# A change to a kernel

A Trainium2 kernel in raw Bass. Each change is traced through the code before it is run; then its result is given, and at the end why.

## The inputs

From the reference program:

~~~python
D_MODEL = 1024
BATCH = 1
SEQ = 256
DEPTH = 2
DEC_BATCH = 1
DEC_SEQ = 32
PAST_LEN = 512
CHUNK = 64
N_A = DEPTH // 2
N_B = DEPTH - N_A
HEAD_DIM = 64
N_HEADS = D_MODEL // HEAD_DIM
DECAY_LORA = 64
AAA_LORA = 64
GATE_LORA = 128
N_GROUPS = 4
EXP_PER_GROUP = 4
N_EXPERTS = N_GROUPS * EXP_PER_GROUP
EXP_HIDDEN = 256
TOP_K_INNER = 2
Q_BLOCK = 128
FORGET_BIAS = 2.0
ALPHA = (2.0 * DEPTH) ** 0.25
BETA = (8.0 * DEPTH) ** -0.25
LN_EPS = 1e-5
GN_EPS = 64e-5
F32 = jnp.float32
kernel_name = 'yoco_rwkv7_fox_hmoe_step'
~~~

The reference program's inputs, by name, type and shape:

~~~text
x_prompt: float32 [1, 256, 1024]
x_sample: float32 [1, 32, 1024]
state_shift: float32 [1, 1, 1024]
state_wkv: float32 [1, 1, 16, 64, 64]
cache_k: float32 [1, 512, 16, 64]
cache_v: float32 [1, 512, 16, 64]
cache_logf: float32 [1, 512, 16]
c_prompt: float32 [1, 1024]
c_sample: float32 [1, 1024]
ada_w: float32 [2, 1024, 6144]
ada_b: float32 [2, 6144]
ln_g: float32 [2, 2, 1024]
ln_b: float32 [2, 2, 1024]
a_mu: float32 [1, 6, 1024]
a_w_rkv: float32 [1, 3, 1024, 1024]
a_w0: float32 [1, 1024]
a_w1: float32 [1, 1024, 64]
a_w2: float32 [1, 64, 1024]
a_a0: float32 [1, 1024]
a_a1: float32 [1, 1024, 64]
a_a2: float32 [1, 64, 1024]
a_g1: float32 [1, 1024, 128]
a_g2: float32 [1, 128, 1024]
a_k_k: float32 [1, 1024]
a_k_a: float32 [1, 1024]
a_r_k: float32 [1, 16, 64]
a_lnx_g: float32 [1, 1024]
a_lnx_b: float32 [1, 1024]
a_w_o: float32 [1, 1024, 1024]
kv_w: float32 [1024, 2048]
f_w: float32 [1024, 16]
f_b: float32 [16]
b_wq: float32 [1, 1024, 1024]
b_wo: float32 [1, 1024, 1024]
rg_w: float32 [2, 1024, 4]
rg_b: float32 [2, 4]
re_w: float32 [2, 1024, 16]
re_b: float32 [2, 16]
exp_wg: float32 [2, 16, 1024, 256]
exp_wu: float32 [2, 16, 1024, 256]
exp_wd: float32 [2, 16, 256, 1024]
~~~

## The kernel

This version passes the check below. Parts that the changes do not touch are left out, as marked.

~~~python
from contextlib import ExitStack
import concourse.bass as bass
import numpy as np
from concourse import mybir
F32 = mybir.dt.float32
I32 = mybir.dt.int32
ALU = mybir.AluOpType
ACT = mybir.ActivationFunctionType
AX = mybir.AxisListType.X
P = 128
D, KT = 1024, 8
TP, TS = 256, 32
T = TP + TS
NTT = 3
TOK = (128, 128, 32)
# ... lines 16 to 18 left out
NG, EPG, NE = 4, 4, 16
FH = 256
C = 64
TROWS = 384
JMAX = 8
NO_ROW = 4000
BIG = 1e30
AHEAD = 1
OWN = 5
ALPHA = 4.0 ** 0.25
DECAY = float(np.exp(-0.5))
LN_EPS, GN_EPS = 1e-5, 64e-5
ACOL = KT * T
GC = 2 * T
# ... lines 33 to 39 stand in the diff
ADA_TURN = 4
ADA_TURNS = ADA_SLOTS // ADA_TURN
ADA_BANK, COL_BANK = (4, 7, 7, 6, 7, 7), (6, 7, 7, 6, 7, 7)
MIXES = (0, 3, 1, 4, 2, 5)
H0 = KT
VEC = {n: i * KT for i, n in enumerate(
# ... lines 46 to 57 left out
CO_SMALL = CO_HST + KT * P
CO_SEL = CO_SMALL + 4 + 16 + 16 + 16 + 8 + 4
NCONST = CO_SEL + C + NTT + 1
class Chain:
    def __init__(self, eng, sem):
        self.eng, self.sem, self.base, self.k, self.turn, self.per = eng, sem, 0, 0, None, 0
    def did(self, ins):
        self.k += 1
        return ins.then_inc(self.sem, 1)
    def settle(self):
        at = self.base + self.k
        self.eng.wait_ge(self.sem, at if self.turn is None else self.turn * self.per + at)
    def link(self, ins):
        self.did(ins)
        self.settle()
# ... lines 73 to 75 left out
        self.base, self.k, self.turn, self.per = self.base + self.k, 0, turn, per
    def leave(self, turns):
        assert self.k == self.per, (self.k, self.per)
        self.base, self.k, self.turn = self.base + turns * self.per, 0, None
# ... lines 80 to 109 left out
        self.at = {}
# ... lines 111 to 126 left out
def wkv_before():
    before, last = {}, {}
    for job, b0 in BANK.items():
        banks = range(b0, b0 + (2 if job[:-1] == "KR" else 1))
        before[job] = sorted({last[b] for b in banks if b in last})
# ... lines 132 to 165 left out
def att_before():
    before, last = {}, {}
    for job, b0 in ABANK.items():
        banks = range(b0, b0 + (2 if job[:-1] in ("S", "SS", "ST") else 1))
        before[job] = sorted({last[b] for b in banks if b in last})
# ... lines 171 to 174 left out
def build(nc, I, O):
    ctx = ExitStack()
    with ctx:
        def sb(name, shape, dt=F32):
            return ctx.enter_context(nc.sbuf_tensor(name, shape, dt))
        def sem(name):
            return ctx.enter_context(nc.semaphore(name))
        con = sb("con", [P, NCONST])
        vec = sb("vec", [P, NVEC])
        mod = sb("mod", [P, 192])
        csil = sb("csil", [P, 32 * KT])
        csig = sb("csig", [P, 2 * KT])
        small = sb("small", [P, 8])
        ring = sb("ring", [P, 2 * WCOL])
# ... lines 189 to 196 stand in the diff
        omka = sb("omka", [P, KT])
        fold = sb("fold", [P, 4 * 2 * KT])
        lnw = sb("lnw", [P, 3 * T])
        VAL = sb("VAL", [P, NTT * NE * 3])
        ARENA = 17 * ACOL
        arena = sb("arena", [P, ARENA])
        ps = ctx.enter_context(nc.psum_tensor("ps", [P, 8, 512], F32))
        ps2 = ps[:].rearrange("p b n -> p (b n)")
        hbuf = [nc.dram_tensor(f"hbuf{i}", (2 * T, 512), F32, kind="Internal").ap() for i in range(2)]
        zbuf = [nc.dram_tensor(f"zbuf{i}", (4 * T, 512), F32, kind="Internal").ap() for i in range(2)]
        tbl = [nc.dram_tensor(f"tbl{i}", (NE * TROWS, 8), I32, kind="Internal").ap() for i in range(2)]
        def cut(a, n):
            assert a + n <= ARENA, (a, n, ARENA)
            return arena[:, a:a + n]
# ... lines 211 to 217 left out
        def co(name, rows=P, cols=P):
            return con[0:rows, CONST[name]:CONST[name] + cols]
        ident, ones = co("ident"), co("ones")
        hselT = con[0:16, CO_HST:CO_HST + KT * P].rearrange("p (k m) -> p k m", k=KT)
        cs = CO_SMALL
# ... lines 223 to 229 stand in the diff
            return vec[:, VEC[name] + k:VEC[name] + k + 1]
        def m(layer, comp, k, stream):
            c = (layer * 48 + comp * 8 + k) * 2 + stream
# ... lines 233 to 245 left out
        at = [10 * ACOL]
        def take(n):
            at[0] += n
            return cut(at[0] - n, n)
# ... lines 250 to 279 left out
        at = [7 * ACOL]
# ... lines 281 to 293 left out
        ER0 = ARENA - 512 - (NSLOT - 1) * ECOL
        er = [cut(ARENA - 512 - (s + 1) * ECOL, ECOL) for s in range(NSLOT - 1)] + [ring[:, 0:ECOL]]
        assert ER0 >= 6 * ACOL and ARENA - 512 - ECOL >= 14 * ACOL
        fw = er[0][:, WCOL:WCOL + KT * 80]
# ... lines 298 to 308 stand in the diff
        RT = take(16 * NTT * 16).rearrange("p (a b) -> p a b", a=16)
        JT = take(8 * JMAX * 16).rearrange("p (a b) -> p a b", a=8)
        LG = take(NTT * 20).rearrange("p (i n) -> p i n", i=NTT)
        lgf = take(T)[0:20]
        assert at[0] <= ER0
        at = [2 * ACOL]
        zin = take(6 * D).rearrange("p (i r d) -> p i r d", i=3, r=2)
        at = [ACOL]
        SEL = [take(NTT * 4 * C) for _ in range(2)]
        at = [ACOL]
        xselJ, yselJ = ([take(512) for _ in range(2)] for _ in range(2))
# ... lines 320 to 327 left out
        names = """consts_in x_in lora_in rw_in wready0 wready1
# ... lines 329 to 331 left out
            st_in st_out
            wkv_mm wkv_dve wkv_act wkv_pool
# ... lines 334 to 341 stand in the diff
        s = {n: sem(n) for n in names}
        ONE_AHEAD = """ada_t y_dve o_dn o_free o_ydve""".split()
        block = ctx.enter_context(nc.Block())
# ... lines 345 to 350 stand in the diff
            return n, before
        @block.sync
        def _(sp):
            sp.dma_start(vec[:], I["vecs"]).then_inc(s["consts_in"], 16)
            sp.dma_start(con[:], I["consts"]).then_inc(s["consts_in"], 16)
            sp.dma_start(small[:], I["small"]).then_inc(s["consts_in"], 16)
            sp.dma_start(act_flat(A_X), I["x"]).then_inc(s["x_in"], 16)
            def weights(slot, j):
                sp.dma_start(wslot[j].rearrange("p k n -> p (k n)"),
                             I["w"][bass.ds(slot, 1)].rearrange("a p n -> p (a n)")).then_inc(wready[j], 16)
# ... lines 361 to 363 left out
            def ada_weights(turn, j):
                sp.dma_start(ada_buf(turn, j), I["w"][turn * ADA_TURN + j]).then_inc(s[f"ada_in{j}"], 16)
# ... lines 366 to 369 left out
            sp.dma_start(lw, I["lora"]).then_inc(s["lora_in"], 16)
# ... lines 371 to 378 left out
            sp.wait_ge(s["ada_done"], 3 * ADA_TURN)
            half(3, 0)
# ... lines 381 to 389 stand in the diff
                    .then_inc(s[f"e_in{e % NSLOT}"], 16)
            def down_dma(e, layer):
                sp.dma_start(er[e % NSLOT][:, WCOL:ECOL], I["experts"][e + layer * NE][:, WCOL:ECOL])\
                    .then_inc(s[f"e_dn{e % NSLOT}"], 16)
            def moe_loads(layer):
                sp.dma_start(rw[:], I["rw"][layer]).then_inc(s["rw_in"], 16)
                for e in range(NSLOT):
# ... lines 397 to 403 left out
                        sp.wait_ge(s["att_act"], AACT_TURN.all)
                    if e == NSLOT - 1:
# ... lines 406 to 425 stand in the diff
            half(4, 0)
            sp.wait_ge(s["o_over"], 2)
# ... lines 428 to 449 left out
        def _(pe):
            mm = nc.tensor.matmul
            def tr(out, in_, n):
                return nc.tensor.transpose(out, in_, ident[0:n, 0:n])
# ... lines 454 to 497 left out
            def lora(n):
# ... lines 499 to 509 left out
                w, rows = LORA2[n]
# ... lines 511 to 541 left out
            HALF = (slice(0, 64), slice(64, 128))
# ... lines 543 to 700 left out
            def moe(layer):
# ... lines 702 to 720 left out
                for i, n in enumerate(TOK):
                    o = ps[:, 0, i * 16:(i + 1) * 16]
                    for i2 in range(i):
                        mm(o, ones, mask[:, i2, :], start=i2 == 0, stop=False)
# ... lines 725 to 740 stand in the diff
                    last = mm(ps[:, 7, 448:464], ones[0:n, :], mask[0:n, i, :], start=i == 0, stop=i == 2)
                last.then_inc(s["cnt_mm"], 1)
                tables(1)
                def rows_in(x, b):
# ... lines 745 to 755 stand in the diff
                    return tr(ps[:, 2 + b, 256:256 + P], hid[b], P)
                def down(slot, b):
                    for f in range(2):
                        for n in range(2):
# ... lines 760 to 793 stand in the diff
                    with pe.Fori(0, np_) as j:
                        n = base + j
                        for b in range(2):
                            pe.wait_ge(s[f"o_gath{b}"], n * 16 + 16 * (layer + 1))
                            rows_in(xselJ[b], b).then_inc(s["o_xt_mm"], 1)
# ... lines 799 to 805 stand in the diff
                        pe.wait_ge(s["y_dve"], (layer + 1) * NE + AHEAD)
# ... lines 807 to 812 stand in the diff
                    c = layer * KT + k
                    if k % 4 == 0:
# ... lines 815 to 949 left out
        def _(dve):
            V = nc.vector
            ch = Chain(dve, s["dve_ch"])
            did, settle, link = ch.did, ch.settle, ch.link
# ... lines 954 to 1045 left out
            def wkv(job):
# ... lines 1047 to 1069 left out
                elif name in ("D", "E16", "E32"):
                    made("L")
                    out, mask = {"D": ("Da", "d16"), "E16": ("E16", "e16"), "E32": ("E32", "e32")}[name]
                    ins = V.tensor_tensor(B[out], bank("L"), chunk_mask(mask), ALU.mult)
# ... lines 1074 to 1085 left out
                elif name in ("vX2", "vX4", "vX8"):
                    made(name[1:])
                    ins = V.tensor_tensor(B["X"], B["X"], bank(name[1:]), ALU.add)
                elif name == "vX16":
                    made("X16")
                    ins = V.tensor_tensor(B["X"], B["X"], bank("X16"), ALU.subtract)
                elif name == "vX32":
                    made("X32")
                    ins = V.tensor_tensor(B["XT"], B["XT"], bank("X32"), ALU.subtract)
                elif name in ("KQ", "RK"):
# ... lines 1096 to 1099 left out
                    ins = V.tensor_tensor(B[name], both[:, :, a, :], chunk_mask(mask), ALU.mult)
                elif name == "vRB":
                    made("RB")
                    ins = V.tensor_tensor(B["RB"], bank("RB"), chunk_mask("nupi64"), ALU.mult)
                elif name == "Sa":
                    made("G")
                    ins = V.tensor_tensor(state_out(i), state_in(i), bank("G"), ALU.add)
                else:
# ... lines 1108 to 1114 left out
                    ins = V.tensor_tensor(state_out(i), src, bc(B["el"], 2, [P, KT, 64]), ALU.mult)
# ... lines 1116 to 1157 left out
            def residual(n, layer, comp, tiles, freed, first):
                Z = acts(ZB[n])
# ... lines 1160 to 1202 left out
            def moe(layer):
# ... lines 1204 to 1214 left out
                def b3(x, n):
                    return bc(x, 2, [P, NTT, n])
# ... lines 1217 to 1222 left out
                gmax, gsum, gp, vm, m1, m2, dm, e2, w1, w2_ = (col(15, j) for j in range(10))
                gsel, eq4, ex = row(0, NG), row(1, NG), row(2, NG)
                em, eq, oh1, oh2, pen = row(3, NE), row(4, NE), row(5, NE), row(6, NE), row(7, NG)
# ... lines 1226 to 1244 left out
                link(V.reciprocal(gp, gsum))
                link(V.tensor_scalar(w1, e2, 1.0, None, ALU.add))
                link(V.reciprocal(w1, w1))
# ... lines 1248 to 1258 stand in the diff
                                            ALU.add, ALU.mult))
                def select(g):
                    if 4 * layer + g >= 2:
                        dve.wait_ge(s["sel_mm"], 4 * layer + g - 1)
                    n4 = [P, NTT, 4, C]
                    V.tensor_tensor(SEL[g % 2].rearrange("p (i e j) -> p i e j", i=NTT, e=4),
                                    place[:, :, 4 * g:4 * g + 4].unsqueeze(3).to_broadcast(n4),
                                    slots1.unsqueeze(1).unsqueeze(1).to_broadcast(n4), ALU.is_equal)\
# ... lines 1267 to 1276 stand in the diff
                select(0)
                select(1)
                table(0)
                select(2)
                table(1)
                select(3)
                link(V.tensor_tensor(posE, place, bc(cE, 1, [P, NTT, NE]), ALU.add))
                dve.wait_ge(s["cnt_mm"], layer + 1)
# ... lines 1285 to 1287 left out
                if layer:
                    dve.wait_ge(s["tbl_scat"], 96)
# ... lines 1290 to 1296 left out
                dve.sem_inc(s["ent_ready"], 1)
# ... lines 1298 to 1324 left out
                dve.sem_inc(s["jobs_ready"], 1)
# ... lines 1326 to 1329 left out
                def weighted(b, y, w):
                    return V.tensor_scalar(y, ps[:, 4 + b, :], w.bitcast(F32), None, ALU.mult)
                n0 = layer * NE
                def step_u(e):
                    dve.wait_ge(s["silu_done"], n0 + e + 1)
                    hidden(e % 2).then_inc(s["hid_ready"], 1)
# ... lines 1336 to 1354 stand in the diff
                        n = base + j
                        for b in range(2):
                            dve.wait_ge(s["o_silu"], n * 2 + b + 1)
                            hidden(b).then_inc(s["o_hid"], 1)
                        for b in range(2):
                            dve.wait_ge(s["o_ht_mm"], n * 2 + b + 1)
                            hidden_turned(b).then_inc(s["o_ht"], 1)
# ... lines 1362 to 1368 stand in the diff
                    dve.wait_ge(s[f"z_in{h}"], 48 * (layer + 1))
                    did(V.tensor_tensor(zin[:, 0:2, 0, c], zin[:, 0:2, 0, c], zin[:, 0:2, 1, c], ALU.add))
                    did(V.tensor_tensor(zin[0:TS, 2, 0, c], zin[0:TS, 2, 0, c], zin[0:TS, 2, 1, c], ALU.add))
# ... lines 1372 to 1458 left out
        def _(act):
            Ac = nc.scalar.activation
            ch = Chain(act, s["act_ch"])
            did, settle, link = ch.did, ch.settle, ch.link
# ... lines 1463 to 1488 left out
            def lora_evac(n):
                f, rows = ((ACT.Tanh, 64), (ACT.Copy, 64), (ACT.Sigmoid, P))[n]
# ... lines 1491 to 1560 left out
            for k in range(KT):
                r = acts(A_XX)[:, k, :]
                Ac(r, r, ACT.Exp, scale=-0.5).then_inc(s["gn_rstd"], 1)
            def layer_norm(n):
# ... lines 1565 to 1571 left out
                Ac(lnmu, ps[:, 4, 0:T], ACT.Copy).then_inc(s["ln_mu"], 1)
# ... lines 1573 to 1583 left out
                           bias=folded(layer, 1, k, 0)).then_inc(s["h_ready"], 1)
            def moe(layer):
# ... lines 1586 to 1620 stand in the diff
                    with act.Fori(0, np_) as j:
# ... lines 1622 to 1640 stand in the diff
            def between(k):
                if k == 2:
# ... lines 1643 to 1721 left out
        def _(pool):
            Pl = nc.gpsimd
# ... lines 1724 to 1734 left out
            def wkv(job):
# ... lines 1736 to 1740 left out
                elif name == "kx":
                    pool.wait_ge(s["wkv_dve"], DVE_TURN.after(i, "bx"))
                    ins = Pl.tensor_tensor(B["kx"][:, :, 0:n], acts(A_K)[:, :, t0:t0 + n], B["kx"][:, :, 0:n], ALU.mult)
                elif name == "rx":
                    pool.wait_ge(s["wkv_act"], ACT_TURN.after(i, "e3"))
                    ins = Pl.tensor_tensor(B["rx"][:, :, 0:n], acts(A_R)[:, :, t0:t0 + n], B["rx"][:, :, 0:n], ALU.mult)
                else:
                    pool.wait_ge(s["wkv_dve"], DVE_TURN.after(i, "D"))
                    ins = Pl.tensor_tensor(B["X"], B["Da"], bc64(con[:, CHUNK["id64"]:CHUNK["id64"] + 64]), ALU.add)
# ... lines 1750 to 1760 left out
            def layer_norm(n):
                Z, Q, layer = acts(ZB[n]), acts(SQB[n]), n // 2
                total, x, ready, done = (zsum_, Z, "z_ready", "ln_sum") if n % 2 else (ssum, Q, "ln_sq", "ln_ssum")
# ... lines 1764 to 1769 left out
                for k in range(OWN, KT):
                    Pl.tensor_tensor(Z[:, k, :], Z[:, k, :], lnmu, ALU.subtract).then_inc(s["ln_cent"], 1)
# ... lines 1772 to 1780 left out
            def moe(layer):
                def places():
                    pool.wait_ge(s["tbl_fill"], 48)
                    pool.wait_ge(s["ent_ready"], layer + 1)
                    for r in range(2):
                        for i, n in enumerate(TOK):
                            Pl.indirect_dma_start(out=tbl[layer],
                                                  out_offset=bass.IndirectOffsetOnAxis(
                                                      ap=SLOT[0:n, 3 * r + i:3 * r + i + 1], axis=0),
# ... lines 1790 to 1853 stand in the diff
            layer_norm(0)
            moe(0)
            Pl.dma_start(fw, I["fw"]).then_inc(s["fw_in"], 16)
            layer_norm(1)
            pool.wait_ge(s["ada_done"], 4 * ADA_TURN)
            Pl.dma_start(clf[0:16, :], I["clf"]).then_inc(s["attn_small"], 16)
            for g in range(NGRP):
                if g >= 2:
                    pool.wait_ge(s["att_mm"], APE_TURN.after(g - 2, "SO"))
                for dst, src in ((CK, "ck"), (CV, "cv")):
                    Pl.dma_start(dst[g % 2], I[src][g]).then_inc(s[f"g_in{g % 2}"], 16)
# ... lines 1865 to 1867 left out
def kernel(x_prompt, x_sample, state_shift, state_wkv, cache_k, cache_v, cache_logf, c_prompt,
# ... lines 1869 to 1873 left out
    np_ = lambda a: np.asarray(a)
# ... lines 1875 to 1882 left out
    rows = [np_(a_mu)[0, i] for i in range(6)] + [np_(a)[0] for a in (a_w0, a_a0, a_k_k, a_k_a)]
# ... lines 1884 to 1886 left out
    cols = [fm(r).reshape(P, KT) for r in rows]
# ... lines 1888 to 1900 left out
    cols = lambda a: np_(a).reshape(2, NE, D, 2, 1, P)
# ... lines 1902 to 1906 left out
    small = np.zeros((P, 8), np.float32)
# ... lines 1908 to 1933 left out
    con = np.zeros((P, NCONST), np.float32)
# ... lines 1935 to 1941 left out
    for n, c in CHUNK.items():
        con[:, c:c + 64] = np.concatenate([chunk[n]] * 2)
    con[:, CO_SCAN:CO_SCAN + T] = np.arange(T) % C != 0
    con[0:16, CO_HST:CO_HST + KT * P] = hs.transpose(2, 1, 0).reshape(16, KT * P)
    tail = [4 - np.arange(4), 16 - np.arange(16), np.arange(16) * TROWS, np.arange(16), np.arange(8),
# ... lines 1947 to 1954 stand in the diff
    for k in range(2):
        for h in range(2):
            ent[:, :, k, 4 * h] = 2 * tok + h
            ent[:, :, k, 4 * h + 1] = 2 * (tok + k * T) + h
    A["ent"] = ent.reshape(P, NTT * 16)
# ... lines 1960 to 1964 left out
    arrays, I = {}, {}
    for n, a in A.items():
# ... lines 1967 to 1970 left out
        I[n] = nc.dram_tensor("in_" + n, a.shape, mybir.dt.from_np(a.dtype), kind="ExternalInput").ap()
# ... lines 1972 to 1986 left out
~~~

## The check

Each version is built for the chip and then run in the instruction-level simulator with its race detector on. The run must end, and the outputs must be finite and agree with the reference within bounds. A version can fail by a data race, a semaphore race, a deadlock, NaN or inf, wrong values, a read of memory that it has not written, or a refusal by the build. The simulator fills memory that was never written with NaN and refuses most reads of bytes that still belong to an earlier tile.

## Change 1, to the kernel above

~~~diff
--- before.py
+++ after.py
@@ -33,7 +33,7 @@
 NGRP = 4
 WCOL = KT * 512
 ECOL = KT * 512 + 2 * D
-NSLOT, NROW = 5, 4
+NSLOT, NPAIR = 5, 8
 JSLOT = (1, 2)
 USES = [len(range(s, NE, NSLOT)) for s in range(NSLOT)]
 ADA_SLOTS = 24
@@ -189,8 +189,8 @@
         rw = sb("rw", [P, KT * 20])
         ENT = sb("ENT", [P, NTT * 2 * 8], I32)
         SLOT = sb("SLOT", [P, NTT * 2], I32)
-        TBL = sb("TBL", [P, NE * 4], I32)
-        IDXJ = [sb(f"IDXJ{b}", [P, 4], I32) for b in range(2)]
+        TBL = sb("TBL", [P, NPAIR * 4], I32)
+        IDXJ, IDXS = ([sb(f"IDX{x}{b}", [P, 4], I32) for b in range(2)] for x in "JS")
         JI = [sb(f"JI{i}", [1, 28], I32) for i in range(2)]
         rn = sb("rn", [16, T])
         shrow = sb("shrow", [P, 2 * KT])
@@ -223,7 +223,7 @@
         c4, c16 = con[:, cs:cs + 4], con[:, cs + 4:cs + 20]
         cE, c15 = con[:, cs + 20:cs + 36], con[:, cs + 36:cs + 52]
         c8 = con[:, cs + 52:cs + 60]
-        slots1, tok2 = con[:, CO_SEL:CO_SEL + C], con[:, CO_SEL + C:CO_SEL + C + NTT]
+        slots1, tok1 = con[:, CO_SEL:CO_SEL + C], con[:, CO_SEL + C:CO_SEL + C + NTT]
         norow = con[:, CO_SEL + C + NTT:CO_SEL + C + NTT + 1]
         eps_ln, eps_gn = con[:, cs + 60:cs + 61], con[:, cs + 61:cs + 62]
         def v(name, k):
@@ -298,11 +298,11 @@
         ewgu = [e[:, 0:WCOL].rearrange("p (k n) -> p k n", k=KT) for e in er]
         ewd = [e[:, WCOL:ECOL].rearrange("p (f n) -> p f n", f=2) for e in er]
         at = [2 * ACOL]
-        xselT = [take(512) for _ in range(2)]
         at_rows = at[0]
         htok = take(3 * D).rearrange("p (i d) -> p i d", i=3)
-        xsel = [cut(at_rows + n * 512, 512) for n in range(NROW)]
-        ysel = [take(512) for _ in range(NROW)]
+        xsel = [cut(at_rows + n * D, D) for n in range(2)]
+        xselT = [cut(at_rows + 2 * D, D), take(D)]
+        ysel = [take(D) for _ in range(2)]
         hsil, hid, hidT = ([take(P) for _ in range(2)] for _ in range(3))
         assert at[0] <= 5 * ACOL
         at = [5 * ACOL]
@@ -334,8 +334,8 @@
             gn_mean gn_cent gn_sq gn_var gn_rstd yo_ready
             z_ready ln_sum ln_ssum ln_cent ln_sq ln_mean ln_mu ln_m2 ln_var ln_inv ln_rstd u_ready x_ready hs_ready
             lg_mm lg_act lg_t ht_mm ht_evac hbuf_out rt_exp_in rt_exp_out mask_ready pos_mm
-            jobs_ready ent_ready tbl_fill tbl_scat sel_ready sel_mm tbl_ready cnt_mm e_in0 e_in1 e_in2 e_in3 e_in4 e_dn0 e_dn1 e_dn2 e_dn3 e_dn4 gath0 gath1 gath2 gath3 xt_mm gu_mm silu_done
-            xt_act hid_ready ht2_mm ht2_ready dn_mm y_dve z_scat0 z_scat1 z_scat2 z_scat3 o_in0 o_in1 oidx o_gath0 o_gath1 o_xt_mm o_xta o_gu o_silu o_hid o_ht_mm o_ht o_dn
+            jobs_ready ent_ready tbl_fill tbl_scat sel_ready sel_mm tbl_ready cnt_mm e_in0 e_in1 e_in2 e_in3 e_in4 e_dn0 e_dn1 e_dn2 e_dn3 e_dn4 gath0 gath1 xt_mm gu_mm silu_done
+            xt_act hid_ready ht2_mm ht2_ready dn_mm y_dve z_scat0 z_scat1 o_in0 o_in1 o_in2 o_in3 oidx o_idx o_gath0 o_gath1 o_xt_mm o_xta o_gu o_silu o_hid o_ht_mm o_ht o_dn
             o_ydve o_scat o_over z_in0 z_in1 zsum zt_mm zt_free
             fw_in attn_small f_mm f_act f_neg f_scan nf_ready kv_out logf_out g_in0 g_in1 att_mm att_dve att_act
             out_done o_free passed dve_ch act_ch pool_ch""".split()
@@ -345,6 +345,13 @@
         wready = [s["wready0"], s["wready1"]]
         def constant(eng):
             eng.sem_inc(s["passed"], 1)
+        def hrows(layer):
+            return hbuf[layer].rearrange("(t h) d -> t (h d)", h=2)
+        def rows_back(eng, layer, h):
+            zr = zbuf[layer].rearrange("(r t h) d -> t r h d", r=2, h=2)
+            for i, n in enumerate(TOK):
+                eng.dma_start(zin[0:n, i, :, h * 512:(h + 1) * 512], zr[i * P:i * P + n, :, h, :])\
+                    .then_inc(s[f"z_in{h}"], 16)
         def further(eng, layer):
             n = eng.value_load(JI[layer][0:1, 24:25], min_val=0, max_val=JMAX // 2)
             before = eng.value_load(JI[0][0:1, 24:25], min_val=0, max_val=JMAX // 2) if layer else 0
@@ -381,9 +388,9 @@
             sp.wait_ge(s["prod_ready"], 1)
             sp.wait_ge(s["st_out"], 32)
             half(3, 1)
-            def expert_dma(slot, e, layer, wsem):
-                sp.dma_start(er[slot],
-                             I["experts"][bass.ds(e + layer * NE, 1)].rearrange("a p n -> p (a n)"))\
+            def expert_dma(slot, e, layer, cols, wsem):
+                sp.dma_start(er[slot][:, cols],
+                             I["experts"][bass.ds(e + layer * NE, 1)].rearrange("a p n -> p (a n)")[:, cols])\
                     .then_inc(wsem, 16)
             def gate_up_dma(e, layer):
                 sp.dma_start(er[e % NSLOT][:, 0:WCOL], I["experts"][e + layer * NE][:, 0:WCOL])\
@@ -406,20 +413,38 @@
                         sp.wait_ge(s["tile_done"], 32 * (layer + 1))
                     gate_up_dma(e, layer)
                     down_dma(e, layer)
-                for e in range(NSLOT, NE):
-                    sp.wait_ge(s["gu_mm"], layer * NE + e - NSLOT + 1)
-                    gate_up_dma(e, layer)
-                    sp.wait_ge(s["dn_mm"], layer * NE + e - NSLOT + 1)
-                    down_dma(e, layer)
+                for i, n in enumerate(TOK):
+                    sp.wait_ge(s["ht_evac"], 6 * layer + 2 * i + 2)
+                    sp.dma_start(hrows(layer)[i * P:i * P + n, :], htok[0:n, i, :]).then_inc(s["hbuf_out"], 16)
+                for e in range(NE - NSLOT):
+                    sp.wait_ge(s["gu_mm"], layer * NE + e + 1)
+                    gate_up_dma(e + NSLOT, layer)
+                    if e % 2:
+                        sp.wait_ge(s["dn_mm"], layer * NPAIR + e // 2 + 1)
+                        for e2 in (e - 1, e):
+                            down_dma(e2 + NSLOT, layer)
+                sp.wait_ge(s["dn_mm"], layer * NPAIR + (NE - NSLOT) // 2 + 1)
+                down_dma(NE - 1, layer)
                 sp.wait_ge(s["jobs_ready"], layer + 1)
                 np_, before = further(sp, layer)
                 with sp.If(np_ > 0):
                     with sp.Fori(0, np_) as j:
                         sp.wait_ge(s["o_dn"], (before + j) * 2 + AHEAD)
+                        ej = []
                         for b in range(2):
-                            sp.wait_ge(s["dn_mm"], layer * NE + JSLOT[b] + NSLOT * (USES[JSLOT[b]] - 1) + 1)
-                            ej = sp.value_load(JI[layer][0:1, bass.ds(j * 2 + b, 1)], min_val=0, max_val=NE - 1)
-                            expert_dma(JSLOT[b], ej, layer, s[f"o_in{b}"])
+                            last = JSLOT[b] + NSLOT * (USES[JSLOT[b]] - 1)
+                            sp.wait_ge(s["gu_mm"], layer * NE + last + 1)
+                            ej.append(sp.value_load(JI[layer][0:1, bass.ds(j * 2 + b, 1)], min_val=0, max_val=NE - 1))
+                            expert_dma(JSLOT[b], ej[b], layer, slice(0, WCOL), s[f"o_in{b}"])
+                        for b in range(2):
+                            last = JSLOT[b] + NSLOT * (USES[JSLOT[b]] - 1)
+                            sp.wait_ge(s["dn_mm"], layer * NPAIR + last // 2 + 1)
+                            expert_dma(JSLOT[b], ej[b], layer, slice(WCOL, ECOL), s[f"o_in{b + 2}"])
+                    sp.wait_ge(s["o_free"], np_ + before + AHEAD)
+                    constant(sp)
+                for i in range(2):
+                    sp.wait_ge(s[f"z_scat{i}"], 16 * (layer + 1) * NPAIR // 2)
+                rows_back(sp, layer, 1)
             moe_loads(0)
             for h in range(2):
                 sp.wait_ge(s[f"z_in{h}"], 48)
@@ -725,16 +750,15 @@
                     last = mm(o, co("up")[0:n, :], mask[0:n, i, :], start=i == 0, stop=True)
                 last.then_inc(s["pos_mm"], 1)
                 pe.wait_ge(s["ht_evac"], 6 * (layer + 1))
-                val = VAL[:].rearrange("p (i e c) -> p i e c", i=NTT, e=NE)
                 def tables(g):
                     pe.wait_ge(s["sel_ready"], 4 * layer + g + 1)
-                    sel = SEL[g % 2].rearrange("p (i e j) -> p i e j", i=NTT, e=4)
-                    for e4 in range(4):
-                        e = 4 * g + e4
+                    for q in range(2):
+                        pair = 2 * g + q
                         for i, n in enumerate(TOK):
-                            for r in HALF:
-                                last = mm(ps[r, 6 + g % 2, 4 * e:4 * e + 3], sel[0:n, i, e4, :],
-                                          val[0:n, i, e, :], start=i == 0, stop=i == 2)
+                            at = (i * 4 + 2 * q) * C
+                            v6 = (i * NE + 2 * pair) * 3
+                            last = mm(ps[:, 6 + g % 2, 8 * pair:8 * pair + 6], SEL[g % 2][0:n, at:at + 2 * C],
+                                      VAL[0:n, v6:v6 + 6], start=i == 0, stop=i == 2)
                     last.then_inc(s["sel_mm"], 1)
                 tables(0)
                 for i, n in enumerate(TOK):
@@ -745,11 +769,10 @@
                     for q in range(4):
                         last = tr(ps[:, b, q * P:(q + 1) * P], x[:, q * P:(q + 1) * P], P)
                     return last
-                def gate_up(slot, b):
+                def gate_up(slot, b, x):
                     for k in range(KT):
-                        o = k % 4 * P + k // 4 * C
                         for j in range(2):
-                            last = mm(ps[64 * j:64 * j + 64, 2 + b, 0:256], xselT[b][:, o:o + C],
+                            last = mm(ps[64 * j:64 * j + 64, 2 + b, 0:256], x(k),
                                       ewgu[slot][:, k, j * 256:(j + 1) * 256], start=k == 0, stop=k == KT - 1)
                     return last
                 def turn_hidden(b):
@@ -760,34 +783,50 @@
                             last = mm(ps[64 * n:64 * n + 64, 4 + b, :], hidT[b][:, f * C:(f + 1) * C],
                                       ewd[slot][:, f, n * 512:(n + 1) * 512], start=f == 0, stop=f == 1)
                     return last
-                n0 = layer * NE
-                def step_t(e):
-                    pe.wait_ge(s[f"gath{e % NROW}"], 16 * (layer * NE // NROW + e // NROW + 1))
-                    rows_in(xsel[e % NROW], e % 2).then_inc(s["xt_mm"], 1)
+                n0, p0 = layer * NE, layer * NPAIR
+                def step_t(p):
+                    pe.wait_ge(s[f"gath{p % 2}"], 16 * ((p0 + p) // 2 + 1))
+                    for k in range(KT):
+                        last = tr(ps[:, k // 4, k % 4 * P:(k % 4 + 1) * P], xsel[p % 2][:, k * P:(k + 1) * P], P)
+                        if k % 4 == 3:
+                            last.then_inc(s["xt_mm"], 1)
                 def step_u(e):
                     pe.wait_ge(s[f"e_in{e % NSLOT}"], 16 * (layer * USES[e % NSLOT] + e // NSLOT + 1))
-                    pe.wait_ge(s["xt_act"], n0 + e + 1)
-                    gate_up(e % NSLOT, e % 2).then_inc(s["gu_mm"], 1)
+                    pe.wait_ge(s["xt_act"], 2 * (p0 + e // 2 + 1))
+                    if e >= 2:
+                        pe.wait_ge(s["ht2_ready"], n0 + e - 1)
+                    c = e % 2 * C
+                    gate_up(e % NSLOT, e % 2, lambda k: xselT[e // 2 % 2][:, k * P + c:k * P + c + C])\
+                        .then_inc(s["gu_mm"], 1)
                 def step_h(e):
                     pe.wait_ge(s["hid_ready"], n0 + e + 1)
                     turn_hidden(e % 2).then_inc(s["ht2_mm"], 1)
-                def step_d(e):
-                    pe.wait_ge(s["ht2_ready"], n0 + e + 1)
-                    pe.wait_ge(s[f"e_dn{e % NSLOT}"], 16 * (layer * USES[e % NSLOT] + e // NSLOT + 1))
-                    if n0 + e >= 2:
-                        pe.wait_ge(s["y_dve"], n0 + e - 1 + AHEAD)
-                    down(e % NSLOT, e % 2).then_inc(s["dn_mm"], 1)
+                def step_d(p):
+                    pe.wait_ge(s["ht2_ready"], n0 + 2 * p + 2)
+                    for e in (2 * p, 2 * p + 1):
+                        pe.wait_ge(s[f"e_dn{e % NSLOT}"], 16 * (layer * USES[e % NSLOT] + e // NSLOT + 1))
+                    pe.wait_ge(s["y_dve"], 2 * (p0 + p) + AHEAD)
+                    for n in range(2):
+                        for f in range(2):
+                            for b in range(2):
+                                last = mm(ps[HALF[b], 4 + n, :], hidT[b][:, f * C:(f + 1) * C],
+                                          ewd[(2 * p + b) % NSLOT][:, f, n * 512:(n + 1) * 512],
+                                          start=f == 0, stop=f == 1)
+                    last.then_inc(s["dn_mm"], 1)
                 step_t(0)
                 for e in range(NE):
-                    if e + 1 < NE:
-                        step_t(e + 1)
                     step_u(e)
                     if e < 2:
                         tables(2 + e)
                     if e:
-                        step_d(e - 1)
-                    step_h(e)
-                step_d(NE - 1)
+                        step_h(e - 1)
+                    if e % 2 == 0:
+                        if e + 2 < NE:
+                            step_t(e // 2 + 1)
+                        if e:
+                            step_d(e // 2 - 1)
+                step_h(NE - 1)
+                step_d(NPAIR - 1)
                 pe.wait_ge(s["jobs_ready"], layer + 1)
                 np_, base = further(pe, layer)
                 with pe.If(np_ > 0):
@@ -799,7 +838,8 @@
                         for b in range(2):
                             pe.wait_ge(s[f"o_in{b}"], n * 16 + 16)
                             pe.wait_ge(s["o_xta"], n * 2 + b + 1)
-                            gate_up(JSLOT[b], b).then_inc(s["o_gu"], 1)
+                            gate_up(JSLOT[b], b, lambda k: xselT[b][:, k % 4 * P + k // 4 * C:][:, 0:C])\
+                                .then_inc(s["o_gu"], 1)
                         for b in range(2):
                             pe.wait_ge(s["o_hid"], n * 2 + b + 1)
                             turn_hidden(b).then_inc(s["o_ht_mm"], 1)
@@ -807,6 +847,7 @@
                         pe.wait_ge(s["o_ydve"], n * 2 + AHEAD)
                         for b in range(2):
                             pe.wait_ge(s["o_ht"], n * 2 + b + 1)
+                            pe.wait_ge(s[f"o_in{b + 2}"], n * 16 + 16)
                             down(JSLOT[b], b).then_inc(s["o_dn"], 1)
                     pe.wait_ge(s["o_ydve"], (np_ + base) * 2 + AHEAD)
                 for k in range(KT):
@@ -1248,11 +1289,11 @@
                 link(V.tensor_tensor(w1, w1, gp, ALU.mult))
                 link(V.tensor_tensor(w2_, w1, e2, ALU.mult))
                 val = VAL[:].rearrange("p (i e c) -> p i e c", i=NTT, e=NE)
-                did(V.tensor_copy(val[:, :, :, 0], b3(tok2, NE)))
+                did(V.tensor_copy(val[:, :, :, 0], b3(tok1, NE)))
                 did(V.tensor_tensor(pr, oh1, b3(w1, NE), ALU.mult))
                 link(V.tensor_tensor(posE, oh2, b3(w2_, NE), ALU.mult))
                 did(V.tensor_tensor(val[:, :, :, 2], pr, posE, ALU.add))
-                link(V.scalar_tensor_tensor(val[:, :, :, 1], oh2, 2.0 * T, val[:, :, :, 0], ALU.mult, ALU.add))
+                link(V.scalar_tensor_tensor(val[:, :, :, 1], oh2, float(T), val[:, :, :, 0], ALU.mult, ALU.add))
                 place = row(11, NE)
                 dve.wait_ge(s["pos_mm"], layer + 1)
                 link(V.scalar_tensor_tensor(place, ps[:, 0, 0:48].rearrange("p (i e) -> p i e", i=NTT), 1.0, mask,
@@ -1267,10 +1308,12 @@
                         .then_inc(s["sel_ready"], 1)
                 def table(g):
                     dve.wait_ge(s["sel_mm"], 4 * layer + g + 1)
-                    t4, p4 = (x.rearrange("p (e c) -> p e c", c=4)[:, 4 * g:4 * g + 4, :]
-                              for x in (TBL[:], ps[:, 6 + g % 2, 0:64]))
-                    did(V.tensor_scalar(t4[:, :, 0:2], p4[:, :, 0:2], norow, None, ALU.add))
-                    did(V.tensor_copy(t4[:, :, 2].bitcast(F32), p4[:, :, 2]))
+                    t4 = TBL[:].rearrange("p (q c) -> p q c", c=4)[:, 2 * g:2 * g + 2, :]
+                    p6 = ps[:, 6 + g % 2, 0:64].rearrange("p (q c) -> p q c", c=8)[:, 2 * g:2 * g + 2, :]
+                    for b, r in enumerate((slice(0, 64), slice(64, 128))):
+                        did(V.tensor_scalar(t4[r, :, 0:2], p6[r, :, 3 * b:3 * b + 2], norow[r, :], None, ALU.add))
+                    for b, r in enumerate((slice(0, 64), slice(64, 128))):
+                        did(V.tensor_copy(t4[r, :, 2].bitcast(F32), p6[r, :, 3 * b + 2]))
                     settle()
                     dve.sem_inc(s["tbl_ready"], 1)
                 dve.wait_ge(s["x_ready"], KT * (2 * layer + 1))
@@ -1336,19 +1379,25 @@
                 def step_h(e):
                     dve.wait_ge(s["ht2_mm"], n0 + e + 1)
                     hidden_turned(e % 2).then_inc(s["ht2_ready"], 1)
-                def step_d(e):
-                    dve.wait_ge(s["dn_mm"], n0 + e + 1)
-                    if n0 + e >= NROW:
-                        dve.wait_ge(s[f"z_scat{e % NROW}"], 16 * ((n0 + e) // NROW))
-                    weighted(e % 2, ysel[e % NROW], TBL[:, 4 * e + 2:4 * e + 3]).then_inc(s["y_dve"], 1)
+                def step_d(p):
+                    dve.wait_ge(s["dn_mm"], layer * NPAIR + p + 1)
+                    if layer * NPAIR + p >= 2:
+                        dve.wait_ge(s[f"z_scat{p % 2}"], 16 * ((layer * NPAIR + p) // 2))
+                    for n in range(2):
+                        weighted(n, ysel[p % 2][:, n * 512:(n + 1) * 512], TBL[:, 4 * p + 2:4 * p + 3])\
+                            .then_inc(s["y_dve"], 1)
                 for e in range(NE):
+                    if e == 1:
+                        table(3)
+                    if e:
+                        step_h(e - 1)
                     step_u(e)
-                    if e:
-                        step_d(e - 1)
-                    step_h(e)
-                    if e < 2:
-                        table(2 + e)
-                step_d(NE - 1)
+                    if e == 0:
+                        table(2)
+                    elif e % 2 == 0:
+                        step_d(e // 2 - 1)
+                step_h(NE - 1)
+                step_d(NPAIR - 1)
                 np_, base = further(dve, layer)
                 with dve.If(np_ > 0):
                     with dve.Fori(0, np_) as j:
@@ -1362,7 +1411,8 @@
                         dve.wait_ge(s["o_free"], n + AHEAD)
                         for b in range(2):
                             dve.wait_ge(s["o_dn"], n * 2 + b + 1 + AHEAD)
-                            weighted(b, yselJ[b], IDXJ[b][:, 2:3]).then_inc(s["o_ydve"], 1)
+                            dve.wait_ge(s["o_idx"], n * 2 + b + 1)
+                            weighted(b, yselJ[b], IDXS[b][:, 2:3]).then_inc(s["o_ydve"], 1)
                 scaled_x(2 * layer + 1)
                 for h in range(2):
                     c = slice(h * 512, (h + 1) * 512)
@@ -1586,35 +1636,34 @@
                 act.wait_ge(s["lg_mm"], layer + 1)
                 Ac(lgf, ps[0:20, 0, 0:T], ACT.Identity, bias=small[0:20, 1 + layer:2 + layer])\
                     .then_inc(s["lg_act"], 1)
+                Ac(small[0:1, 6:7], small[0:1, 1:2], ACT.Exp)
                 for i, n in enumerate(TOK):
                     for hf in range(2):
                         act.wait_ge(s["ht_mm"], layer * 6 + 2 * i + hf + 1)
                         Ac(htok[0:n, i, hf * 512:(hf + 1) * 512], ps[0:n, 2 + 2 * i + hf, :], ACT.Copy)\
                             .then_inc(s["ht_evac"], 1)
-                act.wait_ge(s["ht_evac"], 6 * (layer + 1))
-                for i, n in enumerate(TOK):
-                    act.dma_start(hbuf[layer].rearrange("(t h) d -> t (h d)", h=2)[i * P:i * P + n, :], htok[0:n, i, :]).then_inc(s["hbuf_out"], 16)
                 act.wait_ge(s["rt_exp_in"], 2 * layer + 1)
                 ex = RT[:, 2, 0:12]
                 Ac(ex, ex, ACT.Exp).then_inc(s["rt_exp_out"], 1)
                 act.wait_ge(s["rt_exp_in"], 2 * layer + 2)
                 Ac(RT[:, 15, 21:24], RT[:, 15, 18:21], ACT.Exp).then_inc(s["rt_exp_out"], 1)
-                def rows(b):
-                    return Ac(xselT[b], ps[:, b, :], ACT.Copy)
+                def rows(x, b):
+                    return Ac(x, ps[:, b, :], ACT.Copy)
                 def silu(b):
                     return Ac(hsil[b], ps[:, 2 + b, 0:P], ACT.Silu)
                 n0 = layer * NE
-                def step_t(e):
-                    act.wait_ge(s["xt_mm"], n0 + e + 1)
-                    rows(e % 2).then_inc(s["xt_act"], 1)
+                def step_t(p):
+                    for b in range(2):
+                        act.wait_ge(s["xt_mm"], 2 * (layer * NPAIR + p) + b + 1)
+                        rows(xselT[p % 2][:, b * 512:(b + 1) * 512], b).then_inc(s["xt_act"], 1)
                 def step_u(e):
                     act.wait_ge(s["gu_mm"], n0 + e + 1)
                     silu(e % 2).then_inc(s["silu_done"], 1)
                 step_t(0)
                 for e in range(NE):
-                    if e + 1 < NE:
-                        step_t(e + 1)
                     step_u(e)
+                    if e % 2 == 0 and e + 2 < NE:
+                        step_t(e // 2 + 1)
                 act.wait_ge(s["jobs_ready"], layer + 1)
                 np_, base = further(act, layer)
                 with act.If(np_ > 0):
@@ -1622,19 +1671,15 @@
                         n = base + j
                         for b in range(2):
                             act.wait_ge(s["o_xt_mm"], n * 2 + b + 1)
-                            rows(b).then_inc(s["o_xta"], 1)
+                            rows(xselT[b][:, 0:512], b).then_inc(s["o_xta"], 1)
                         for b in range(2):
                             act.wait_ge(s["o_gu"], n * 2 + b + 1)
                             silu(b).then_inc(s["o_silu"], 1)
                     act.wait_ge(s["o_free"], np_ + base + AHEAD)
                     constant(act)
-                for i in range(NROW):
-                    act.wait_ge(s[f"z_scat{i}"], 16 * (n0 + NE) // NROW)
-                zr = zbuf[layer].rearrange("(r t h) d -> t r h d", r=2, h=2)
-                for h in range(2):
-                    for i, n in enumerate(TOK):
-                        act.dma_start(zin[0:n, i, :, h * 512:(h + 1) * 512], zr[i * P:i * P + n, :, h, :])\
-                            .then_inc(s[f"z_in{h}"], 16)
+                for i in range(2):
+                    act.wait_ge(s[f"z_scat{i}"], 16 * (layer + 1) * NPAIR // 2)
+                rows_back(act, layer, 0)
             layer_norm(0)
             moe(0)
             layer_norm(1)
@@ -1790,64 +1835,69 @@
                                                   in_=ENT[0:n, (2 * i + r) * 8:(2 * i + r + 1) * 8], in_offset=None,
                                                   bounds_check=NE * TROWS - 1, oob_is_err=False)\
                                 .then_inc(s["tbl_scat"], 16)
-                def gather(x, idx, done):
-                    Pl.indirect_dma_start(out=x, out_offset=None, in_=hbuf[layer],
+                def gather(x, rows, idx, last, done):
+                    Pl.indirect_dma_start(out=x, out_offset=None, in_=rows,
                                           in_offset=bass.IndirectOffsetOnAxis(ap=idx, axis=0),
-                                          bounds_check=2 * T - 1, oob_is_err=False).then_inc(done, 16)
-                def scatter(y, idx, done):
-                    Pl.indirect_dma_start(out=zbuf[layer],
+                                          bounds_check=last, oob_is_err=False).then_inc(done, 16)
+                def scatter(y, rows, idx, last, done):
+                    Pl.indirect_dma_start(out=rows,
                                           out_offset=bass.IndirectOffsetOnAxis(ap=idx, axis=0),
                                           in_=y, in_offset=None,
-                                          bounds_check=4 * T - 1, oob_is_err=False).then_inc(done, 16)
-                n0 = layer * NE
-                def fetch(e):
-                    if e >= NROW:
-                        pool.wait_ge(s["xt_mm"], n0 + e - NROW + 1)
-                    gather(xsel[e % NROW], TBL[:, 4 * e:4 * e + 1], s[f"gath{e % NROW}"])
-                def send(e):
-                    pool.wait_ge(s["y_dve"], n0 + e + 1 + AHEAD)
-                    scatter(ysel[e % NROW], TBL[:, 4 * e + 1:4 * e + 2], s[f"z_scat{e % NROW}"])
-                def fetch_jobs(j, n):
+                                          bounds_check=last, oob_is_err=False).then_inc(done, 16)
+                p0 = layer * NPAIR
+                zrows = zbuf[layer].rearrange("(t h) d -> t (h d)", h=2)
+                def fetch(p):
+                    pool.wait_ge(s["tbl_ready"], 4 * layer + p // 2 + 1)
+                    if p >= 2:
+                        pool.wait_ge(s["xt_mm"], 2 * (p0 + p - 1))
+                    gather(xsel[p % 2], hrows(layer), TBL[:, 4 * p:4 * p + 1], T - 1, s[f"gath{p % 2}"])
+                def send(p):
+                    pool.wait_ge(s["y_dve"], 2 * (p0 + p + 1) + AHEAD)
+                    scatter(ysel[p % 2], zrows, TBL[:, 4 * p + 1:4 * p + 2], 2 * T - 1, s[f"z_scat{p % 2}"])
+                def job_numbers(j):
                     for b in range(2):
                         row = pool.value_load(JI[layer][0:1, bass.ds(j * 2 + (12 + b), 1)], min_val=0,
                                               max_val=NE * TROWS - C)
                         for h in range(2):
                             Pl.dma_start(IDXJ[b][64 * h:64 * h + 64], tbl[layer][bass.ds(row, C), 4 * h:4 * h + 4])\
                                 .then_inc(s["oidx"], 16)
+                def job_rows(n):
                     pool.wait_ge(s["oidx"], n * 64 + 64 * (layer + 1))
                     constant(pool)
                     for b in range(2):
-                        gather(xselJ[b], IDXJ[b][:, 0:1], s[f"o_gath{b}"])
+                        gather(xselJ[b], hbuf[layer], IDXJ[b][:, 0:1], 2 * T - 1, s[f"o_gath{b}"])
                 pool.wait_ge(s["hbuf_out"], 48 * (layer + 1))
-                pool.wait_ge(s["tbl_ready"], 4 * layer + 1)
-                for e in range(NROW):
-                    fetch(e)
+                for p in range(2):
+                    fetch(p)
                 places()
-                pool.wait_ge(s["tbl_ready"], 4 * layer + 2)
-                for e in range(NROW, NROW + 2):
-                    fetch(e)
-                for e in range(NE):
-                    if e == 2:
+                for p in range(NPAIR):
+                    if p + 2 < NPAIR:
+                        fetch(p + 2)
+                    send(p)
+                    if p == 1:
                         pool.wait_ge(s["tbl_scat"], 96 * (layer + 1))
-                        pool.wait_ge(s["tbl_ready"], 4 * layer + 4)
                         pool.wait_ge(s["jobs_ready"], layer + 1)
                         np_, base = further(pool, layer)
-                        fetch_jobs(0, base)
-                    if e + NROW + 2 < NE:
-                        if (e + NROW + 2) % 4 == 0:
-                            pool.wait_ge(s["tbl_ready"], 4 * layer + (e + NROW + 2) // 4 + 1)
-                        fetch(e + NROW + 2)
-                    send(e)
+                        job_numbers(0)
+                    if p == 4:
+                        job_rows(base)
                 with pool.If(np_ > 0):
                     with pool.Fori(0, np_) as j:
                         n = base + j
                         for b in range(2):
+                            pool.wait_ge(s[f"o_gath{b}"], n * 16 + 16 * (layer + 1))
+                            constant(pool)
+                            Pl.tensor_copy(IDXS[b][:], IDXJ[b][:]).then_inc(s["o_idx"], 1)
+                        pool.wait_ge(s["o_idx"], n * 2 + 2)
+                        pool.wait_ge(s["o_xt_mm"], n * 2 + 2)
+                        job_numbers(j + 1)
+                        job_rows(n + 1)
+                        for b in range(2):
                             pool.wait_ge(s["o_ydve"], n * 2 + b + 1 + AHEAD)
                             constant(pool)
-                            scatter(yselJ[b], IDXJ[b][:, 1:2], s["o_scat"])
+                            scatter(yselJ[b], zbuf[layer], IDXS[b][:, 1:2], 4 * T - 1, s["o_scat"])
                         pool.wait_ge(s["o_scat"], n * 32 + 32)
                         pool.sem_inc(s["o_free"], 1)
-                        fetch_jobs(j + 1, n + 1)
                 for b in range(2):
                     pool.wait_ge(s[f"o_gath{b}"], (np_ + base) * 16 + 16 * (layer + 1))
                     pool.sem_inc(s["o_over"], 1)
@@ -1947,8 +1997,8 @@
             [LN_EPS, GN_EPS, 0, 0]]
     con[:, CO_SMALL:CO_SEL] = np.concatenate(tail)
     con[:, CO_SEL:CO_SEL + C] = 1 + np.arange(C)
-    con[:, CO_SEL + C:CO_SEL + C + NTT] = 2 * (np.arange(NTT)[None, :] * P + i[:, None]) - NO_ROW
-    con[:, CO_SEL + C + NTT] = NO_ROW + i // C
+    con[:, CO_SEL + C:CO_SEL + C + NTT] = np.arange(NTT)[None, :] * P + i[:, None] - NO_ROW
+    con[:, CO_SEL + C + NTT] = NO_ROW
     A["consts"] = con
     ent = np.zeros((P, NTT, 2, 8), np.int32)
     tok = np.arange(NTT)[None, :] * P + i[:, None]
~~~

### Trace

1. The hunks, in order.
- `NROW` gives way to `NPAIR = 8`.
- `TBL` has 32 columns; `IDXS` is new; `tok2` becomes `tok1`.
- Arena at `2 * ACOL`: `xsel` and `xselT[0]` overlay `htok`; `xselT[1]` and `ysel` are D wide.
- Semaphores: `gath2/3`, `z_scat2/3` go; `o_in2`, `o_in3`, `o_idx` come.
- Helpers `hrows`, `rows_back`; `expert_dma` takes `cols`.
- SP: takes over the `hbuf` store, waits on `dn_mm` per pair, splits job loads, issues `rows_back(sp, layer, 1)`.
- PE: `tables` per pair; `step_t` fills banks 0, 1; `step_d` fills banks 4, 5; new order; `o_in2/3` wait.
- DVE: `val` with T, `table` per half, `step_d` per pair, new order, `o_idx` wait.
- ACT: extra Exp on `small`, store removed, `step_t` per pair, `rows_back(act, layer, 0)`.
- Pool: full-row gather and scatter, `job_numbers`, `job_rows`, copy into `IDXS`.
- Host constants `tok1`, `norow`.

2. Space. With `at_rows` = 4608, `htok` ends at 7680, `xselT[1]` at 8704, `ysel` at 10752, six tiles of 128 at 11520. `5 * ACOL` = 11520, so the assert holds with equality. SBUF shrinks by 32 columns and grows by 8. One semaphore fewer.

3. Overlay of `htok`. `xselT[0]` covers `htok[:, 2]`. SP now reads `htok` tile i after `ht_evac >= 6*layer + 2i + 2`. Pool waits `hbuf_out >= 48*(layer+1)`, all three stores, before `fetch(0)`. ACT writes `xselT[0]` only after `xt_mm`, which follows `gath0`. The removed ACT block took only its `ht_evac` wait, which SP now carries per tile.

4. Tables. Pair q uses `SEL` columns `(4i + 2q)*64` to +128 and `VAL` six columns, into `ps[:, 6 + g%2, 8*pair : 8*pair + 6]`. Partitions 0-63 are slots of expert 2·pair, read at columns 0-2; partitions 64-127 are read at columns 3-5. DVE reads exactly that with `3 * b`. Filled slots give token − 4000 + 4000; empty slots give 4000, above both bounds 287 and 575. `zrows` row `r*T + t` matches `"(r t h)"` in `rows_back`.

5. Does `tables(2)` rewrite bank 6 under `table(0)`? PE waits `sel_ready >= 3`; DVE issues `select(2)` after the `settle()` of `table(0)`. Likewise `select(3)` follows `table(1)` for bank 7. The count in `ps[:, 7, 448:464]` is read before DVE's `step_u(0)`; those lines are left out, and PE's `tables(3)` at e = 1 keeps its guard `sel_ready >= 4` only. In the old order `step_h(0)` stood before `tables(3)`; the new loop runs `step_u(1)`, `tables(3)`, then `step_h(0)`.

6. That reorder needs tracing. Old PE at e = 0: `step_u(0)`, `tables(2)`, `step_h(0)` with `hid_ready >= 1`; then e = 1, `tables(3)`. DVE raises `hid_ready` in `step_u(0)`, after `dve.wait_ge(s["cnt_mm"], layer + 1)` and the left-out entry and job code, which is where the counts in bank 7 would be read. So the old wait put `tables(3)` behind that code. New PE: `step_u(0)`, `tables(2)`, `step_t(1)`, `step_u(1)`, `tables(3)`. Its waits are `e_in`, `xt_act >= 2`, `sel_ready >= 3`, `gath1`, `sel_ready >= 4`; `ht2_ready` only from e = 2.

7. Do any of these carry DVE's progress past `select(3)`? `gath0`, `gath1` come from `fetch(0)`, `fetch(1)`, which wait `hbuf_out` and `tbl_ready >= 1`, raised in `table(0)`; `places()` with `ent_ready` comes after them. `xt_act` comes from ACT, which waits `xt_mm`. `sel_ready >= 4` is raised by `select(3)`, printed before the `cnt_mm` wait. None reaches beyond it. PE's write to `ps[:, 7, 48:62]` is thus unordered against whatever DVE reads from bank 7 after `cnt_mm`. The read itself is in left-out lines, but `cnt_mm` is raised on the matmul into `ps[:, 7, 448:464]` and DVE waits on it, so that read follows the wait. The Trainium skill, page "PSUM — Partial Sum Buffer", states that two engines on one bank and quadrant collide even at disjoint columns. A hand-over is lost here. The same holds for `posE`'s operand only if it is in PSUM; `place` was copied out of bank 0 before `select(0)`.

8. Main pipeline, banks 0, 1. PE `step_t(p+1)` at e = 2p follows `step_u(2p)`, which waited `xt_act >= 2(p+1)`. ACT's write of `xselT[(p+1)%2]` follows `gu_mm >= 2p+1`, past the readers of pair p−1. `fetch(p)` waits `xt_mm >= 2(p0+p−1)`, the readers of pair p−2. Closed.

9. Banks 2, 3. `gate_up(e)` waits `ht2_ready >= e−1`, so DVE has finished bank e%2 for e−2. `turn_hidden(e−1)` waits `hid_ready >= e`. `hsil[b]` rewritten after `gu_mm(e)`, behind that same wait. `hidT[0]` for e = 2p+2: PE issues `step_d(p)` at e = 2p+2, and `step_h(2p+2)` at e = 2p+3; matmuls complete in program order per "TensorE: Matmul & The Clock Gate", so `ht2_mm` covers the read. `hidT[1]` likewise.

10. Banks 4, 5. `step_d(p)` waits `y_dve >= 2(p0+p) + 1`: p = 0 needs the preset 1, p = 7 needs 15. Total per layer stays 16. `send(p)` waits 2(p+1)+1; `ysel` reuse waits `z_scat` 16·(p//2); final 64 per semaphore matches four scatters each.

11. Weight slots. Down load of expert 5 waits `dn_mm >= 1`; experts 5, 6 replace 0, 1. At e = 9, experts 13, 14 wait `dn_mm >= 5` (pair 4 holds 8, 9). Expert 15 waits 6 (pair 5 holds 10). PE `step_d(2)` needs expert 5, issued after `dn_mm >= 1`; `step_u(7)` needs SP at e = 2, reached after the same. Job slots: last users 11 and 12, `dn_mm >= 6` and `7`. No cycle.

12. Pool order. `fetch(4)` needs `tbl_ready >= 3`, `fetch(6)` needs 4; DVE makes these at e = 0 and 1. `send(0)` needs PE `step_d(0)` at e = 2 after `step_t(2)`, whose `gath0 >= 32` comes from `fetch(2)`, issued earlier. No deadlock.

13. Job loop. `IDXS` copy waits on the gathers; `job_numbers(j+1)` waits `o_idx` and `o_xt_mm`; DVE waits `o_idx`. The next copy follows `o_scat`, itself behind `o_ydve`. SP's `rows_back` waits `o_free` and `z_scat`. The extra Exp writes column 6 while the bias reads columns 1 or 2.

14. Weighing. Counts, values and space close. The one open place is bank 7: `tables(3)` lost the `hid_ready` wait that held it behind DVE's count read. DVE will in practice be far ahead, and the read is not printed, so the finding depends on the detector treating the bank as the unit. Forecast: a data race reported on bank 7 in layer 0, with a pass as the second outcome.

Verdict before the run: it fails with a data race (chance of passing: 36 in 100).

### Result

The version failed with a data race.

~~~text
PsumBankConflict: PSUM bank conflict (core 0): PE WRITE(ps) and the earlier DVE READ(ps) both use PSUM bank 7, partitions 0-31, and nothing orders them: the earlier instruction is DVE instruction #369 and engine PE is only synchronized with DVE instructions through #367.
Prior Instruction I-6401 : DVE TensorCopy wait:S[cnt_mm]>=1 out=[dt.float32@arena_set+13184:[[39168, 1], [1, 16]]] in=[dt.float32@ps_set+4032:[[4096, 1], [1, 16]]]  update:S[dve_ch]++1
Current Instruction I-3310 :  PE Matmult wait:S[sel_ready]>=4 out=[dt.float32@ps_set+3632:[[4096, 128], [1, 6]]] in=[dt.float32@VAL_set+36:[[144, 128], [1, 6]], dt.float32@arena_set+3072:[[39168, 128], [1, 128]]] start_tensor_calc=True stop_tensor_calc=False tile_size=(128, 128) tile_position=(0, 0) 
~~~

## Trying a fix

Steps 6 and 7 found this: `tables(3)` writes `ps[:, 7, 48:54]` with only `sel_ready` >= 4, while DVE #369 reads the counts behind `cnt_mm` and PE knows DVE through #367. PE needs the lost `hid_ready` order before `tables(3)`; layer 1 shares the line.

~~~diff
--- before.py
+++ after.py
@@ -817,4 +817,6 @@
                 for e in range(NE):
                     step_u(e)
+                    if e == 1:
+                        pe.wait_ge(s["hid_ready"], n0 + 1)
                     if e < 2:
                         tables(2 + e)
~~~

DVE raises `hid_ready` to `n0 + 1` in `step_u(0)`, behind the count read, and the passing kernel relied on that same count. No cycle arises: `step_u(0)` needs only `gu_mm` of expert 0 through ACT, and DVE asks for `tables(3)` later, in `table(3)`. Space and totals do not change. The remaining risk is a second fault behind the first, in the job loop, the overlays or the left-out lines. Chance of passing: 77 in 100.

The patched version passed the check.

The run confirms that the `hid_ready` wait orders bank 7 in the simulator; no chip ran it. It cures the fault and keeps the new loop order, but `tables(3)` can no longer overlap DVE's entry and job code or `hidden(0)`. `ent_ready` before `tables(3)` would likely do, resting on left-out lines. The forecast's "needs only `gu_mm` of expert 0" is false: DVE first passes `cnt_mm`, the `sel_mm` waits and, in layer 1, `tbl_scat`.

## Why change 1 failed

The rule comes from the Trainium skill, "PSUM — Partial Sum Buffer": two engines may not use one bank and 32-partition quadrant at once, even at disjoint columns. Before the change, the `hid_ready` wait in `step_h(0)` kept it, since that call stood before `tables(3)`. By that page, an overlap on a chip raises `PSUM_COLLISION` and can give the reader wrong counts; whether the timing overlaps there is not run.

The trace in hindsight. The trace's forecast was right, and steps 6 and 7 decided it. Step 7 inferred the count read from left-out lines; I-6401 confirms it. The result settles step 14's doubt: the detector takes bank and quadrant as the unit.

Step 7's "write to `ps[:, 7, 48:62]`" overstates the range: pairs 6 and 7 write columns 48 to 53 and 56 to 61. Step 5's "read before DVE's `step_u(0)`" also rested on left-out lines. Step 14's "DVE will in practice be far ahead" was a guess; chip timing is not run. The trace named no second fault, and the patched version showed none in the check.

To carry over. When a change reorders steps in an engine's loop, list the waits that used to stand before each PSUM access and check that one still orders it after the other engine's last read or write of that bank and quadrant, including accesses at disjoint columns.
